# A change to a kernel

A Trainium2 kernel in raw Bass. Each change is traced through the code before it is run; then its result is given, and at the end why.

## The inputs

From the reference program:

~~~python
D_MODEL = 1024
BATCH = 1
SEQ = 256
DEPTH = 1
DEC_BATCH = 8
DEC_SEQ = 1
PAST_LEN = 1024
PAGE_SIZE = 128
GDN_HEADS = 8
GDN_DK = 128
GDN_DV = 128
CONV_WIDTH = 4
GDN_CHUNK = 64
GDN_QK_W = GDN_HEADS * GDN_DK
GDN_V_W = GDN_HEADS * GDN_DV
CONV_DIM = 2 * GDN_QK_W + GDN_V_W
MLA_HEADS = 8
Q_LORA = 512
KV_LORA = 512
QK_NOPE = 128
QK_ROPE = 64
V_HEAD = 128
MLA_V_W = MLA_HEADS * V_HEAD
ROPE_THETA = 10000.0
Q_BLOCK = 128
ATTN_SCALE = (QK_NOPE + QK_ROPE) ** -0.5
N_EXPERTS = 32
TOP_K = 4
D_EXPERT = 1024
SWIGLU_LIMIT = 7.0
SWIGLU_ALPHA = 1.702
EXPERT_BLOCK = 128
NORM_EPS = 1e-6
IN_SIZES = (CONV_DIM, GDN_V_W, GDN_HEADS, GDN_HEADS, Q_LORA, KV_LORA, QK_ROPE, D_MODEL, D_MODEL)
IN_COLS = CONV_DIM + GDN_V_W + 2 * GDN_HEADS + Q_LORA + KV_LORA + QK_ROPE + 2 * D_MODEL
kernel_name = 'hybrid_gdn_mla_moe_adaln_step'
~~~

The reference program's inputs, by name, type and shape:

~~~text
x_prompt: float32 [1, 256, 1024]
x_sample: float32 [8, 1, 1024]
c_prompt: float32 [1, 1024]
c_sample: float32 [8, 1024]
cache_kv: float32 [1, 80, 128, 512]
cache_pe: float32 [1, 80, 128, 64]
state_ssm: float32 [1, 8, 8, 128, 128]
state_conv: float32 [1, 8, 3, 3072]
page_table: int32 [8, 8]
norm_mix_w: float32 [1, 1024]
norm_ffn_w: float32 [1, 1024]
w_ada: float32 [1, 1024, 6144]
b_ada: float32 [1, 6144]
w_in: float32 [1, 1024, 7248]
conv_w: float32 [1, 3072, 4]
A_log: float32 [1, 8]
dt_bias: float32 [1, 8]
gdn_norm_w: float32 [1, 128]
w_o_gdn: float32 [1, 1024, 1024]
q_norm_w: float32 [1, 512]
kv_norm_w: float32 [1, 512]
w_uq: float32 [1, 512, 1536]
w_uk: float32 [1, 8, 512, 128]
w_uv: float32 [1, 8, 512, 128]
w_o_mla: float32 [1, 1024, 1024]
w_out: float32 [1, 1024, 1024]
w_router: float32 [1, 1024, 32]
b_router: float32 [1, 32]
w_gu: float32 [1, 32, 1024, 2048]
b_gu: float32 [1, 32, 2048]
w_dn: float32 [1, 32, 1024, 1024]
b_dn: float32 [1, 32, 1024]
w_ada_final: float32 [1024, 2048]
b_ada_final: float32 [2048]
norm_final_w: float32 [1024]
~~~

## The kernel

This version passes the check below. Parts that the changes do not touch are left out, as marked.

~~~python
from contextlib import ExitStack
import numpy as np
import concourse.bass as bass
from concourse import mybir
F32 = mybir.dt.float32
I32 = mybir.dt.int32
ALU = mybir.AluOpType
ACT = mybir.ActivationFunctionType
AX = mybir.AxisListType.X
AXY = mybir.AxisListType.XY
P = 128
D = 1024
KD = D // P
NPR = 256
NSA = 8
T = NPR + NSA
H = 8
CONVT = 3 * H
RING = 6
CH = 4096
PAGES = 8
NPHYS = 80
LORA = 4
ROPE = 64
SCALE = (128 + 64) ** -0.5
EPS = 1e-6
NEG = -1e30
NE = 32
SLOT = 64
NJ = 48
NJ1 = NJ + 1
LEVELS = 7
MOD_PRE = 7
C_ID, C_ONE, C_U, C_STR, C_PERM = 0, 128, 256, 384, 512
C_LEV = 640
C_COS = C_LEV + LEVELS * P
C_SIN = C_COS + T
C_NEG = C_SIN + T
C_IOTA = C_NEG + 384
C_J = C_IOTA + SLOT
C_J64 = C_J + NJ1
C_E = C_J64 + NJ1
C_B8 = C_E + 1
C_EPS = C_B8 + 16
C_TWO = C_EPS + 1
C_OWN = C_TWO + P
NCONST = C_OWN + NSA
S_NMIX, S_NFFN, S_NFIN = 0, 8, 16
S_NQ, S_NKV, S_NGDN = 24, 28, 32
S_BADA = 33
S_ALOG = S_BADA + 64
S_DT = S_ALOG + 8
S_BR = S_DT + 8
S_CW = S_BR + NE
S_WSM = S_CW + CONVT * 4
WSM = 16 + ROPE + 32
S_CT = S_WSM + KD * WSM
NSMALL = S_CT + KD * 32
ADA, QKV, ADA2, SSM, ZZ, CQ, CKV, UQN, UQR, UK, UV, UKT = 0, 4, 10, 22, 24, 26, 27, 28, 29, 30, 31, 32
KV_AT = (UKT + 1, UKT + 7, UKT + 13, UKT + 19)
OG, GA, GB = KV_AT[0] + 4, KV_AT[1] + 4, KV_AT[2] + 4
UV2 = KV_AT[3] + 4
OM, WO = UV2 + 1, UV2 + 3
NCH = WO + 2
assert NCH % RING == 0
def ada_chunk(i):
    return ADA + i if i < 4 else ADA2 + i - 4
def kv_chunk(b, what):
    return KV_AT[2 * (b // 4) + what] + b % 4
KV_OF = {kv_chunk(b, what): (b, what) for b in range(NSA) for what in range(2)}
def build_program(nc, t):
    ctx = ExitStack()
    with ctx:
        def sb(name, shape, dt=F32):
            return ctx.enter_context(nc.sbuf_tensor(name, shape, dt))
        def sem(name):
            return ctx.enter_context(nc.semaphore(name))
        ring = [sb(f"ring{i}", [P, CH]) for i in range(RING)]
        con = sb("con_sb", [P, NCONST])
# ... lines 80 to 86 left out
        regC = sb("regC", [P, 10240])
        pages_sb = sb("pages_sb", [1, NSA * PAGES], I32)
        banks = ctx.enter_context(nc.psum_tensor("banks", [P, 8, 512], F32))
        bank = [banks[:, i, :] for i in range(8)]
        ident = con[:, C_ID:C_ID + P]
        ones = con[:, C_ONE:C_ONE + P]
        upto = con[:, C_U:C_U + P]
        before = con[:, C_STR:C_STR + P]
# ... lines 95 to 99 left out
        wsm = small[:, S_WSM:S_WSM + KD * WSM].rearrange("p (k c) -> p k c", k=KD)
        convw = small[:, S_CW:S_CW + CONVT * 4].rearrange("p (m j) -> p m j", j=4)
        qkvT = regA[:, :].rearrange("p (m t) -> p m t", t=T)
        oG = regB
        def cut(reg, at, *shape):
            n = 1
            for s in shape:
                n *= s
            v = reg[:, at:at + n]
            if len(shape) == 2:
                v = v.rearrange("p (a b) -> p a b", b=shape[1])
            if len(shape) == 3:
                v = v.rearrange("p (a b c) -> p a b c", b=shape[1], c=shape[2])
            return v
        upad = cut(regC, 0, 3, 3 + NPR)
        sigb = cut(regC, 800, 2, T)
        sqb = cut(regC, 1400, 2, T)
        rsb = cut(regC, 2900, 2, T)
        modA = cut(regC, 2300, KD, 9)
        convp = sb("convp", [P, CONVT, 3])
        smt = cut(regC, 2500, 2, CONVT, NSA)
        mrow = sb("mrow", [P, 2, P])
        bgm = sb("bgm", [NSA, H * NSA])
        egB = sb("egB", [P, H * NSA])
        beta_tok = sb("beta_tok", [P, 3, H])
        g_tok = sb("g_tok", [P, 3, H])
        G4 = 4 * P
        AT = cut(regC, 0, 2, G4)
        Xm = cut(regC, 1024, 2, G4)
        XTm = cut(regC, 2048, 2, G4)
# ... lines 130 to 132 left out
        VB = cut(regC, 6144, 2, G4)
        KBG = cut(regC, 7168, 2, G4)
# ... lines 135 to 220 left out
        root_ready = sem("root_ready")
# ... lines 222 to 233 left out
        silu_done = sem("silu_done")
        l2sq = sem("l2sq")
        l2ss = sem("l2ss")
        l2done = sem("l2done")
# ... lines 238 to 243 left out
        def stage(name):
            if name not in names:
                names[name] = sem(name)
            return names[name]
# ... lines 248 to 253 left out
        def once(name):
            for line, steps in once_steps.items():
                if name in steps:
                    return stage(line), steps.index(name) + 1
# ... lines 258 to 290 left out
        def weights(pe, n):
            pe.wait_ge(slot_in[n % RING], arrive[n])
            return ring[n % RING][:, :].rearrange("p (k c) -> p k c", c=512)
        pe_mm = nc.tensor.matmul
        def chunk_k(n, m, k):
            return ring[n % RING][:, k * 512 + m * P:k * 512 + (m + 1) * P]
# ... lines 297 to 319 left out
        HALF = D // 2
        both = con[0:2, C_TWO:C_TWO + P]
        def number_of_items(eng):
            eng.wait_ge(*once("items_ready"))
            return eng.value_load(items[0:1, 0:1], min_val=1, max_val=NJ)
        def moe_loads(sp):
            def load(c, e):
                if c < 4:
                    src = wgu[bass.ds(e, 1), :, CH * c:CH * (c + 1)].rearrange("a p n -> p (a n)")
                    sp.dma_start(ring[c][:, :], src).then_inc(slot_in[c], 16)
                else:
                    src = wdn[bass.ds(e, 1), :, 4 * (c - 4):4 * (c - 3), :].rearrange("a p m n -> p (a m) n")
                    sp.dma_start(ring[c][:, :].rearrange("p (m n) -> p m n", m=4), src).then_inc(slot_in[c], 16)
            def load_bias(e):
                sp.dma_start(brow[0:2, :], t["biases"][bass.ds(e, 1), :, :].rearrange("a h n -> h (a n)")).then_inc(brow_in, 16)
# ... lines 335 to 337 left out
            K = number_of_items(sp)
# ... lines 339 to 346 left out
        def moe_tensor(pe):
            K = number_of_items(pe)
            def gather(n):
                pe.wait_ge(sel_new, n)
                for i, r in tok_tiles:
                    for y in range(2):
                        mm = pe_mm(bank[2][SLOT * y:SLOT * (y + 1), :], lhsT=self_[0:r, i, :],
                                   rhs=h2tok[0:r, i, 4 * y:4 * y + 4, :].rearrange("p k c -> p (k c)"),
                                   start=(i == 0), stop=(i == 2), skip_group_check=True)
                mm.then_inc(gathered, 1)
            def turn_gathered(n):
                pe.wait_ge(gtok_copied, n)
                for q in range(4):
                    mm = pe_mm(bank[3][:, P * q:P * (q + 1)], lhsT=gtok[:, P * q:P * (q + 1)], rhs=ident, start=True, stop=True)
                mm.then_inc(g_turned, 1)
            def scatter(j):
                pe.wait_ge(ytok_copied, j + 1)
                pe.wait_ge(selT_copied, j + 1)
                for q in range(4):
                    b = (6, 2)[q % 2]
                    if q >= 2:
                        pe.wait_ge(acc_added, j * 4 + q)
                    for y in range(2):
                        r = slice(SLOT * y, SLOT * (y + 1))
                        mm = pe_mm(bank[b + y][:, 0:T], lhsT=ytok[r, P * q:P * (q + 1)], rhs=selT[r, :], start=True, stop=True)
                    mm.then_inc(scattered, 1)
# ... lines 373 to 375 left out
            with pe.Fori(0, NJ) as j:
                with pe.If(j < K):
# ... lines 378 to 410 left out
                    for m in range(8):
# ... lines 412 to 422 left out
                        if m == 3:
                            mm.then_inc(moe_read, 1)
                    pe_mm(bank[5][:, :], lhsT=both, rhs=brow[0:2, 2 * HALF:3 * HALF], start=False, stop=True, skip_group_check=True).then_inc(moe_read, 1)
            scatter(K)
        def moe_scalar(act):
            A = nc.scalar.activation
            K = number_of_items(act)
# ... lines 430 to 433 left out
            with act.Fori(0, NJ) as j:
                with act.If(j < K):
                    act.wait_ge(selT_turned, j + 1)
                    A(selT[:, :], bank[4][:, 0:T], ACT.Copy).then_inc(selT_copied, 1)
                    act.wait_ge(gmin_ready, j + 1)
                    A(sgm[:, :], gmn[:, :], ACT.Sigmoid, scale=1.702).then_inc(sig_ready, 1)
                    act.wait_ge(gathered, j + 2)
                    A(gtok[:, :], bank[2][:, :], ACT.Copy).then_inc(gtok_copied, 1)
# ... lines 442 to 449 left out
        LINKS = 2
        def moe_vector(dve, link):
            V = nc.vector
            K = number_of_items(dve)
# ... lines 454 to 457 left out
            def choose(col):
                for i, r in tok_tiles:
                    ins = V.tensor_scalar(self_[0:r, i, :], iota[0:r, :], rr[0:r, i, col], None, ALU.is_equal)
                return ins
            def add(j):
                for q in range(4):
                    b = (6, 2)[q % 2]
                    dve.wait_ge(scattered, j * 4 + (q + 1))
                    pair = acc[:, q::4, :]
                    V.tensor_tensor(pair, pair, banks[:, b:b + 2, 0:T], ALU.add).then_inc(acc_added, 1)
# ... lines 468 to 471 left out
                    def after(ins):
                        n[0] += 1
                        ins.then_inc(moe_line, 1)
                        dve.wait_ge(moe_line, j * LINKS + n[0])
# ... lines 476 to 532 left out
        def _(pe):
            def sum_squares(out, sq, k):
                for i in range(k):
                    mm = pe_mm(out, lhsT=ones, rhs=sq(i), start=(i == 0), stop=(i == k - 1))
                return mm
# ... lines 538 to 540 left out
            def modulate(i, b):
                n = ada_chunk(i)
                weights(pe, n)
                for k in range(KD):
                    for q in range(4):
                        mm = pe_mm(bank[b][32 * q:32 * q + 32, 0:P], lhsT=cT[:, k, :], rhs=chunk_k(n, q, k),
                                   start=(k == 0), stop=(k == KD - 1))
                mm.then_inc(mod_ready, 1)
            def turn_mod(i, b):
                pe.wait_ge(mod_row, i + 1)
                pe_mm(bank[b][:, 0:P], lhsT=mrow[:, i % 2, :], rhs=ident, start=True, stop=True).then_inc(mod_turned, 1)
            for i in range(5):
                if i < 4:
                    if i >= 2:
                        pe.wait_ge(mod_row, i - 1)
                    modulate(i, i % 2)
                if i >= 1:
                    if i >= 3:
                        pe.wait_ge(mod_evac, i - 2)
                    turn_mod(i - 1, 2 + (i - 1) % 2)
            pe.wait_ge(h_ready, 1)
            for i, (a, b) in enumerate(((0, P), (P, NPR), (NPR, T))):
                for k in range(KD):
                    mm = pe_mm(bank[6][0:b - a, 16 * i:16 * i + 16], lhsT=hT[:, k, a:b], rhs=wsm[:, k, 0:16],
                               start=(k == 0), stop=(k == KD - 1))
            mm.then_inc(ab_ready, 1)
            for m in range(CONVT):
                n = QKV + m // 4
                weights(pe, n)
                if m >= 4:
                    pe.wait_ge(proj_evac, m - 3)
                for k in range(KD):
                    mm = pe_mm(bank[m % 4][:, 0:T], lhsT=chunk_k(n, m % 4, k), rhs=hT[:, k, :],
                               start=(k == 0), stop=(k == KD - 1))
                mm.then_inc(proj_ready, 1)
            def step_mod(i, turn):
                if i < 16:
                    pe.wait_ge(mod_row, i - 1)
                    modulate(i, i % 2)
                if turn:
                    pe.wait_ge(mod_evac, i - 2)
                    turn_mod(i - 1, 2 + (i - 1) % 2)
            pe.wait_ge(proj_evac, CONVT)
            for i in range(4, MOD_PRE):
                step_mod(i, i > 4)
            for i in range(2 * H):
                if MOD_PRE + i <= 16:
                    step_mod(MOD_PRE + i, True)
                pe.wait_ge(l2sq, i + 1)
                if i >= 2:
                    pe.wait_ge(l2done, i - 1)
                pe_mm(bank[4 + i % 2][:, 0:T], lhsT=ones, rhs=sqb[:, i % 2, :], start=True, stop=True).then_inc(l2ss, 1)
            pe.wait_ge(bg_done, 1)
            for c in range(2):
                pe_mm(bank[6][:, 64 + 16 * c:72 + 16 * c], lhsT=upto, rhs=g_tok[:, c, :], start=True, stop=True)
                pe_mm(bank[6][:, 72 + 16 * c:80 + 16 * c], lhsT=ones, rhs=g_tok[:, c, :], start=True, stop=True)
            pe.wait_ge(stage("bgm_ready"), 1)
            mm = pe_mm(bank[6][:, 96:160], lhsT=ones[0:NSA, :], rhs=bgm[0:NSA, :], start=True, stop=True)
            mm.then_inc(once("cum_ready")[0], 1)
            pe.wait_ge(l2done, 2 * H)
            for c in range(2):
                tok = slice(c * P, (c + 1) * P)
                for g in range(2):
                    for w in range(2):
# ... lines 605 to 607 left out
                        for i in range(4):
                            mm = pe_mm(bk[:, i * P:(i + 1) * P],
                                       lhsT=qkvT[:, H * (1 + w) + 4 * g + i, tok], rhs=ident,
                                       start=True, stop=True)
                        mm.then_inc(tr_ready, 1)
# ... lines 613 to 652 left out
                for g in range(2):
                    pe.wait_ge(stage("x_done"), (c + 1) * 2 * LEVELS if g == 1 else (c + 1) * 2 * LEVELS - 1)
                    for i in range(4):
                        s = slice(i * P, (i + 1) * P)
# ... lines 657 to 682 left out
            def state_product(w, g, base):
                for y in range(2):
                    for j in range(4):
                        mm = pe_mm(bank[base + y][32 * j:32 * j + 32, :], lhsT=x32[:, w * H + 4 * g + j, :],
                                   rhs=ssm_view[g][:, j, 4 * y:4 * y + 4, :].rearrange("p b v -> p (b v)"), start=True, stop=True)
                return mm
# ... lines 689 to 718 left out
            for h in range(H):
                pe.wait_ge(stage("on_sq"), h + 1)
                if h >= 2:
                    pe.wait_ge(stage("on_rs"), h - 1)
                pe_mm(bank[h % 2][:, 0:T], lhsT=ones, rhs=msq[:, h % 2, :], start=True, stop=True).then_inc(stage("on_ss"), 1)
            pe.wait_ge(stage("on_rs"), H)
            for m in range(H):
# ... lines 726 to 754 left out
            for m in range(12):
# ... lines 756 to 759 left out
                W = 1024 if m < 8 else 512
# ... lines 761 to 773 left out
            for h in range(H):
                pe.wait_ge(stage("kn_evac"), h - 3) if h >= 4 else pe.wait_ge(stage("q_evac"), 12)
                for k in range(LORA):
                    mm = pe_mm(bank[4 + h % 4][:, 0:NPR], lhsT=wk[:, k, h, :], rhs=latT[:, k, 0:NPR], start=(k == 0), stop=(k == LORA - 1))
# ... lines 778 to 788 left out
            for h in range(H + 1):
# ... lines 790 to 798 left out
                if h >= 1:
# ... lines 800 to 805 left out
                    pe.transpose(w[:, P:256], mp[j % 2][:, P:256], ident)
                    pe.transpose(w[:, 256:384], mp[j % 2][:, 256:384], ident).then_inc(stage("pa_turned"), 1)
                    pe.wait_ge(stage("pa_pcopied"), j + 1)
                    if j >= 2:
# ... lines 810 to 833 left out
            def project(first, last):
                for m in range(first, last):
# ... lines 836 to 844 left out
                    if m >= 2:
                        kind, r = (m - 2) // 8, (m - 2) % 8 + 1
                        pe.wait_ge(stage("gate_sig" if kind in (1, 2) else "out_evac"), (0, 0, 8, 8, 16)[kind] + r)
                    for k in range(KD):
                        mm = pe_mm(bank[4 + m % 2][:, 0:T], lhsT=chunk_k(n, m % 4, k), rhs=rhs[:, k, :], start=(k == 0), stop=(k == KD - 1))
                    mm.then_inc(stage("out_ready"), 1)
            for q in range(2):
# ... lines 852 to 884 left out
                for g in range(PAGES):
                    pe_mm(bank[2 + g // 4][:, P * (g % 4):P * (g % 4 + 1)], lhsT=ps_[q][:, P * g:P * (g + 1)], rhs=ident, start=True, stop=True)
                pe_mm(bank[7][0:NSA, 0:P], lhsT=ps_[q][:, 1024:1032], rhs=ident, start=True, stop=True).then_inc(stage("p_turned"), 1)
                project(16 * q + 4, 16 * q + 8)
                pe.wait_ge(stage("pT_copied"), q + 1)
# ... lines 890 to 957 left out
            pe_mm(bank[7][0:NE, 1:2], lhsT=before[0:NE, 0:NE], rhs=cntc[0:NE, 0:1], start=True, stop=True)
            pe_mm(bank[7][0:1, 2:3], lhsT=cntc[0:NE, 0:1], rhs=ones[0:NE, 0:1], start=True, stop=True).then_inc(stage("route"), 1)
            pe.wait_ge(*once("e1h_ready"))
            pe_mm(bank[7][0:1, 8:8 + NJ1], lhsT=con[0:NE, C_E:C_E + 1], rhs=e1h[0:NE, :], start=True, stop=True).then_inc(stage("route"), 1)
# ... lines 962 to 971 left out
        def _(act):
            line = [0]
            def link(ins):
                line[0] += 1
                ins.then_inc(act_line, 1)
                act.wait_ge(act_line, line[0])
            A = nc.scalar.activation
            act.wait_ge(inputs_in, 64)
            A(hT[:, :, :], xT[:, :, :], ACT.Square).then_inc(sq_ready, 1)
            def root(out, sums, scale):
                return A(out, sums, ACT.Sqrt, scale=scale, bias=con[:, C_EPS:C_EPS + 1])
            act.wait_ge(ss_ready, 1)
            act.wait_ge(*once("upad_zero"))
            root(rsb[:, 0, :], bank[4][:, 0:T], 1.0 / D).then_inc(root_ready, 1)
            def mod_rows(i, b):
                act.wait_ge(mod_ready, i + 1)
                if i >= 2:
                    act.wait_ge(mod_turned, i - 1)
                A(mrow[:, i % 2, :], bank[b][:, 0:P], ACT.Copy).then_inc(mod_row, 1)
            for i in range(4):
                mod_rows(i, i % 2)
            for m in range(CONVT + 1):
                if m < CONVT:
                    act.wait_ge(proj_ready, m + 1)
                    if m >= 3:
                        act.wait_ge(conv_done, m - 2)
                    elif m == 0:
                        act.wait_ge(*once("upad_zero"))
                    b = bank[m % 4]
                    A(samp[:, m, 3, :], b[:, NPR:T], ACT.Copy)
                    A(convp[:, m, :], b[:, NPR - 3:NPR], ACT.Copy)
                    A(upad[:, m % 3, 3:3 + NPR], b[:, 0:NPR], ACT.Copy).then_inc(proj_evac, 1)
                if m >= 1:
                    act.wait_ge(conv_done, m)
                    if m >= 3:
                        act.wait_ge(silu_done, m - 2)
                    A(sigb[:, (m - 1) % 2, 0:NPR], qkvT[:, m - 1, 0:NPR], ACT.Sigmoid).then_inc(sig_done, 1)
            act.wait_ge(stage("conv_s"), 1)
            A(smt[:, 1, :, :], smt[:, 0, :, :], ACT.Sigmoid).then_inc(sig_done, 1)
            for i in range(4, MOD_PRE):
                mod_rows(i, i % 2)
            act.wait_ge(ab_ready, 1)
            act.wait_ge(stage("ab_copied"), 1)
            A(beta_tok[:, :, :], gsc[:, 0, :, :], ACT.Sigmoid).then_inc(ab_act, 1)
            link(A(gsc[:, 2, :, :], gsc[:, 1, :, :], ACT.Abs))
            link(A(gsc[:, 2, :, :], gsc[:, 2, :, :], ACT.Exp, scale=-1.0))
            link(A(gcol[:, 0, :], small[:, S_ALOG:S_ALOG + 8], ACT.Exp))
            A(gsc[:, 2, :, :], gsc[:, 2, :, :], ACT.Ln, bias=1.0).then_inc(ab_act, 1)
            act.wait_ge(silu_done, CONVT + 1)
            for i in range(2 * H + 1):
                if i < 2 * H:
                    if i >= 2:
                        act.wait_ge(l2ss, i - 1)
                    A(sqb[:, i % 2, :], qkvT[:, i, :], ACT.Square).then_inc(l2sq, 1)
                if MOD_PRE + i < 16:
                    mod_rows(MOD_PRE + i, (MOD_PRE + i) % 2)
                if i >= 1:
                    act.wait_ge(l2ss, i)
                    if i >= 3:
                        act.wait_ge(l2done, i - 2)
                    root(rsb[:, (i - 1) % 2, :], bank[4 + (i - 1) % 2][:, 0:T], 1.0).then_inc(root_ready, 1)
            for c in range(2):
                if c == 0:
                    act.wait_ge(*once("cum_ready"))
                    A(egB[:, :], bank[6][:, 96:160], ACT.Exp).then_inc(stage("egB_ready"), 1)
                    act.wait_ge(l2done, 2 * H)
                    act.wait_ge(stage("cum_copied"), 1)
                else:
                    act.wait_ge(stage("gd_out"), 2)
                    act.wait_ge(stage("cum_copied"), 2)
                A(gcol[:, 1, :], gcol[:, 0, :], ACT.Exp).then_inc(stage("gexp"), 1)
                A(gcol[:, 4, :], gsc[:, 0, 0, :], ACT.Exp).then_inc(stage("gexp"), 1)
                A(gcol[:, 3, :], gsc[:, 0, 1, :], ACT.Exp).then_inc(stage("gexp"), 1)
                for q, (w, g) in enumerate(((0, 0), (1, 0), (0, 1), (1, 1))):
                    act.wait_ge(tr_ready, 4 * c + q + 1)
                    A((K2 if w == 0 else VB)[:, g, :], bank[2 * w + g][:, :], ACT.Copy).then_inc(tr_evac, 1)
                for g in range(2):
                    b0 = 4 - 4 * g
# ... lines 1050 to 1067 left out
            act.wait_ge(*once("x32_zero"))
            A(x32[:, :, 0:NSA], qkvT[:, :, NPR:T], ACT.Copy).then_inc(once("x32_ready")[0], 1)
            act.wait_ge(stage("sample_products"), 3)
            for j in range(4):
# ... lines 1072 to 1077 left out
            for h in range(H + 1):
                if h < H:
                    if h >= 2:
                        act.wait_ge(stage("on_ss"), h - 1)
                    A(msq[:, h % 2, :], oG[:, h, :], ACT.Square).then_inc(stage("on_sq"), 1)
                if h >= 1:
                    act.wait_ge(stage("on_ss"), h)
                    if h >= 3:
                        act.wait_ge(stage("on_rs"), h - 2)
                    root(mrs[:, (h - 1) % 2, :], bank[(h - 1) % 2][:, 0:T], 1.0 / P).then_inc(root_ready, 1)
            for m in range(H):
                act.wait_ge(stage("z_ready"), m + 1)
# ... lines 1090 to 1094 left out
            for m in range(8):
                act.wait_ge(stage("lat_ready"), m + 1)
                A((cqT if m < 4 else latT)[:, m % 4, :], bank[4 + m % 4][:, 0:T], ACT.Copy).then_inc(stage("lat_evac"), 1)
            act.wait_ge(*once("kpe_ready"))
            A(kpeT[:, :], bank[0][:, 0:T], ACT.Copy).then_inc(once("kpe_copied")[0], 1)
            act.wait_ge(stage("lat_evac"), 8)
            act.wait_ge(stage("z_gated"), H)
            for i in range(2 * LORA):
                if i >= 2:
                    act.wait_ge(stage("lss"), i - 1)
                A(msq[:, i % 2, :], (cqT if i < 4 else latT)[:, i % 4, :], ACT.Square).then_inc(stage("lsq"), 1)
                if i % LORA == LORA - 1:
                    act.wait_ge(stage("lss"), i + 1)
                    root(mrs[:, i // LORA, :], bank[2 + i // LORA][:, 0:T], 1.0 / (LORA * P)).then_inc(root_ready, 1)
            for m in range(12):
                act.wait_ge(stage("q_ready"), m + 1)
                A(qnT[:, m, :] if m < 8 else qpeT[:, m - 8, :], bank[4 + m % 4][:, 0:T], ACT.Copy).then_inc(stage("q_evac"), 1)
            for h in range(H):
                act.wait_ge(stage("kn_ready"), h + 1)
# ... lines 1114 to 1117 left out
            for h in range(H + 1):
                if h < H:
# ... lines 1120 to 1123 left out
                    A(mp[h % 2][:, 0:P], msc[h % 2][:, 0:P], ACT.Exp, bias=st[:, 2:3], scale=SCALE, accum_out=st[:, 4:5])
                    A(mp[h % 2][:, P:384], msc[h % 2][:, P:384], ACT.Exp, bias=st[:, 3:4], scale=SCALE, accum_out=st[:, 5:6]).then_inc(stage("pa_exp"), 1)
                if h >= 1:
                    j = h - 1
# ... lines 1128 to 1147 left out
            def evacuate(first, last):
                for m in range(first, last):
                    act.wait_ge(stage("out_ready"), m + 1)
                    b = bank[4 + m % 2][:, 0:T]
                    if m < 8:
                        A(yA[:, m, :], b, ACT.Copy).then_inc(stage("out_evac"), 1)
                    elif m < 16:
                        if m >= 10:
                            act.wait_ge(stage("gated"), m - 9)
                        A(gsig[:, m % 2, :], b, ACT.Sigmoid).then_inc(stage("gate_sig"), 1)
                    else:
                        A(gB[:, m - 16, :], b, ACT.Sigmoid).then_inc(stage("gate_sig"), 1)
# ... lines 1160 to 1185 left out
            act.wait_ge(stage("out_evac"), 24)
            A(msq2[:, :, :], xT[:, :, :], ACT.Square).then_inc(sq_ready, 1)
            act.wait_ge(ss_ready, 2)
            root(mrs2[:, :], bank[4][:, 0:T], 1.0 / D).then_inc(root_ready, 1)
            act.wait_ge(stored, 64)
            for i in range(6):
# ... lines 1192 to 1196 left out
            for i in range(3):
                A(ex[:, i, :], lg[:, i, :], ACT.Exp, bias=rst[:, 0, i:i + 1]).then_inc(stage("route_exp"), 1)
            moe_scalar(act)
            act.wait_ge(*once("x2_ready"))
            A(msq2[:, :, :], xT[:, :, :], ACT.Square).then_inc(sq_ready, 1)
            act.wait_ge(ss_ready, 3)
            root(mrs2[:, :], bank[0][:, 0:T], 1.0 / D).then_inc(root_ready, 1)
        @block.vector
        def _(dve):
            line = [0]
            V = nc.vector
            def link(ins):
                line[0] += 1
                ins.then_inc(dve_line, 1)
                dve.wait_ge(dve_line, line[0])
            def norm_mod(r, x, out, sc, sh, nw, rs, A9):
                link(V.scalar_tensor_tensor(A9, mod[:, sc:sc + KD, :], 1.0,
                                            small[:, nw:nw + KD].unsqueeze(2).to_broadcast([P, KD, 9]), ALU.add, ALU.mult))
                dve.wait_ge(root_ready, (1, 28, 29)[r])
                link(V.reciprocal(rs, rs))
                link(V.tensor_tensor(out, x, rs.unsqueeze(1).to_broadcast([P, KD, T]), ALU.mult))
                for k in range(KD):
                    link(V.tensor_scalar(out[:, k, 0:NPR], out[:, k, 0:NPR], A9[:, k, 0:1], mod[:, sh + k, 0:1], ALU.mult, ALU.add))
                link(V.tensor_tensor(out[:, :, NPR:T], out[:, :, NPR:T], A9[:, :, 1:9], ALU.mult))
                V.tensor_tensor(out[:, :, NPR:T], out[:, :, NPR:T], mod[:, sh:sh + KD, 1:9], ALU.add).then_inc(h_ready, 1)
                dve.wait_ge(h_ready, r + 1)
            dve.wait_ge(inputs_in, 64)
            link(V.memset(upad[:, :, 0:3], 0.0))
            link(V.memset(gsc[:, :, :, :], 0.0))
            V.memset(rsb[:, :, :], 0.0).then_inc(once("upad_zero")[0], 1)
            def mod_bias(i, b):
                dve.wait_ge(mod_turned, i + 1)
                V.tensor_tensor(mod[:, 4 * i:4 * i + 4, :], bank[b][:, 0:P].rearrange("p (m c) -> p m c", c=32)[:, :, 0:9],
                                small[:, S_BADA + 4 * i:S_BADA + 4 * i + 4].unsqueeze(2).to_broadcast([P, 4, 9]),
                                ALU.add).then_inc(mod_evac, 1)
            for i in range(4):
                mod_bias(i, 2 + i % 2)
            dve.wait_ge(mod_evac, 4)
            dve.wait_ge(*once("upad_zero"))
            norm_mod(0, xT[:, :, :], hT[:, :, :], 8, 0, S_NMIX, rsb[:, 0, :], modA[:, :, :])
            for m in range(CONVT + 1):
                if m < CONVT:
                    dve.wait_ge(proj_evac, m + 1)
                    u = upad[:, m % 3, :]
                    y = qkvT[:, m, 0:NPR]
                    link(V.tensor_scalar(y, u[:, 0:NPR], convw[:, m, 0:1], None, ALU.mult))
                    for j in range(1, 3):
                        link(V.scalar_tensor_tensor(y, u[:, j:j + NPR], convw[:, m, j:j + 1], y, ALU.mult, ALU.add))
                    V.scalar_tensor_tensor(y, u[:, 3:3 + NPR], convw[:, m, 3:4], y, ALU.mult, ALU.add).then_inc(conv_done, 1)
                if m >= 1:
                    dve.wait_ge(sig_done, m)
                    V.tensor_tensor(qkvT[:, m - 1, 0:NPR], qkvT[:, m - 1, 0:NPR], sigb[:, (m - 1) % 2, 0:NPR], ALU.mult).then_inc(silu_done, 1)
            for j in range(4):
                dst = smt[:, 0, :, :] if j == 0 else smt[:, 1, :, :]
                link(V.tensor_tensor(dst, samp[:, :, j, :], convw[:, :, j:j + 1].to_broadcast([P, CONVT, NSA]), ALU.mult))
                if j:
                    ins = V.tensor_tensor(smt[:, 0, :, :], smt[:, 0, :, :], smt[:, 1, :, :], ALU.add)
                    if j < 3:
                        link(ins)
                    else:
                        ins.then_inc(stage("conv_s"), 1)
            dve.wait_ge(sig_done, CONVT + 1)
            V.tensor_tensor(qkvT[:, :, NPR:T], smt[:, 0, :, :], smt[:, 1, :, :], ALU.mult).then_inc(silu_done, 1)
            dve.wait_ge(ab_ready, 1)
            dve.wait_ge(dve_line, line[0])
            for i, n in ((0, P), (1, P), (2, NSA)):
                link(V.tensor_copy(gsc[0:n, 0, i, :], bank[6][0:n, 16 * i:16 * i + 8]))
                ins = V.tensor_tensor(gsc[0:n, 1, i, :], bank[6][0:n, 16 * i + 8:16 * i + 16], small[0:n, S_DT:S_DT + 8], ALU.add)
                if i < 2:
                    link(ins)
                else:
                    ins.then_inc(stage("ab_copied"), 1)
            dve.wait_ge(ab_act, 2)
            link(V.tensor_scalar(gsc[:, 1, :, :], gsc[:, 1, :, :], 0.0, None, ALU.max))
            link(V.tensor_tensor(gsc[:, 1, :, :], gsc[:, 1, :, :], gsc[:, 2, :, :], ALU.add))
            dve.wait_ge(act_line, 3)
            V.scalar_tensor_tensor(g_tok[:, :, :], gsc[:, 1, :, :], -1.0, gcol[:, 0, :].unsqueeze(1).to_broadcast([P, 3, H]),
                                   ALU.mult, ALU.mult).then_inc(bg_done, 1)
            dve.wait_ge(bg_done, 1)
            V.tensor_tensor(bgm[0:NSA, :].rearrange("p (h b) -> p h b", h=H), ident[0:NSA, 0:NSA].unsqueeze(1).to_broadcast([NSA, H, NSA]),
                            g_tok[0:NSA, 2, :].unsqueeze(2).to_broadcast([NSA, H, NSA]), ALU.mult).then_inc(stage("bgm_ready"), 1)
            for i in range(4, MOD_PRE - 1):
                mod_bias(i, 2 + i % 2)
            for i in range(2 * H):
                if MOD_PRE + i <= 16:
                    mod_bias(MOD_PRE - 1 + i, 2 + (MOD_PRE - 1 + i) % 2)
                dve.wait_ge(root_ready, i + 2)
                link(V.reciprocal(rsb[:, i % 2, :], rsb[:, i % 2, :]))
                V.scalar_tensor_tensor(qkvT[:, i, :], qkvT[:, i, :], P ** -0.5 if i < H else 1.0, rsb[:, i % 2, :], ALU.mult, ALU.mult).then_inc(l2done, 1)
                dve.wait_ge(l2done, i + 1)
            dve.wait_ge(*once("cum_ready"))
            dve.wait_ge(stage("egB_ready"), 1)
            V.tensor_copy(cumc[:, :, :], bank[6][:, 64:96].rearrange("p (c e) -> p c e", c=2)).then_inc(once("cum_read")[0], 1)
            dve.wait_ge(*once("cum_read"))
            for c in range(2):
                if c == 1:
                    dve.wait_ge(stage("gd_out"), 2)
                link(V.tensor_copy(gcol[:, 0, :], cumc[:, c, 0:8]))
                link(V.tensor_copy(gsc[:, 0, 0, :], cumc[:, c, 8:16]))
                V.tensor_tensor(gsc[:, 0, 1, :], cumc[:, c, 8:16], cumc[:, c, 0:8], ALU.subtract).then_inc(stage("cum_copied"), 1)
                dve.wait_ge(stage("gexp"), 3 * c + 3)
                link(V.tensor_tensor(gcol[:, 2, :], gcol[:, 1, :], beta_tok[:, c, :], ALU.mult))
                for g in range(2):
                    b0 = 4 - 4 * g
                    hs = slice(4 * g, 4 * g + 4)
                    def heads(v):
                        return v.rearrange("p (h t) -> p h t", h=4)
                    def col(v):
                        return v.unsqueeze(2).to_broadcast([P, 4, P])
                    def row(v):
                        return v.unsqueeze(1).to_broadcast([P, 4, P])
# ... lines 1308 to 1321 left out
                    link(V.tensor_copy(heads(Xm[:, g, :]), row(ident)))
                    V.tensor_copy(heads(XTm[:, g, :]), row(ident)).then_inc(stage("prep_done"), 1)
                    dve.wait_ge(stage("prep_done"), 2 * c + g + 1)
                for lv in range(LEVELS):
# ... lines 1326 to 1356 left out
            def own_rows(g, out):
                link(V.tensor_tensor(stmp[:, :].rearrange("p (b v) -> p b v", b=NSA),
                                     banks[:, 2 * g:2 * g + 2, :].rearrange("p y (b v) -> p (y b) v", b=4), own, ALU.mult))
                return V.tensor_reduce(out, stmp[:, :].rearrange("p (b v) -> p v b", b=NSA), AX, ALU.add)
# ... lines 1361 to 1365 left out
            for g in range(2):
                link(V.tensor_tensor(vnr[:, g, :], bank[4][:, P * g:P * (g + 1)], ksr[:, g, :], ALU.subtract))
                link(V.tensor_scalar(vnr[:, g, :], vnr[:, g, :], betac[:, g:g + 1], None, ALU.mult))
                V.tensor_tensor(vnm[:, g, :].rearrange("p (b v) -> p b v", b=NSA), vnr[:, g, :].unsqueeze(1).to_broadcast([P, NSA, P]),
                                own, ALU.mult).then_inc(stage("vnm_ready"), 1)
            for u in range(4):
                g, y = u // 2, u % 2
                dve.wait_ge(stage("outer"), u + 1)
                S = ssm_view[g][:, :, 4 * y:4 * y + 4, :].rearrange("p h b v -> p h (b v)")
                V.tensor_tensor(S, S, banks[:, 4 * y:4 * y + 4, :], ALU.add).then_inc(stage("snew"), 1)
            for g in range(2):
                dve.wait_ge(stage("oss_ready"), g + 1)
                own_rows(g, ksr[:, g, :]).then_inc(stage("oss_row"), 1)
                dve.wait_ge(stage("oss_row"), g + 1)
            for h in range(H):
                dve.wait_ge(root_ready, 18 + h)
                link(V.reciprocal(mrs[:, h % 2, :], mrs[:, h % 2, :]))
                V.scalar_tensor_tensor(oG[:, h, :], oG[:, h, :], small[:, S_NGDN:S_NGDN + 1], mrs[:, h % 2, :], ALU.mult, ALU.mult).then_inc(stage("on_rs"), 1)
                dve.wait_ge(stage("on_rs"), h + 1)
            for m in range(H):
                dve.wait_ge(stage("z_sig"), m + 1)
                V.tensor_tensor(zsig[:, m % 2, :], zsig[:, m % 2, :], bank[m % 4][:, 0:T], ALU.mult).then_inc(stage("z_evac"), 1)
                dve.wait_ge(stage("z_evac"), m + 1)
                V.tensor_tensor(oG[:, m, :], oG[:, m, :], zsig[:, m % 2, :], ALU.mult).then_inc(stage("z_gated"), 1)
            def rotate(x, turned):
                link(V.tensor_tensor(rot[:, :], turned, sinT, ALU.mult))
                link(V.tensor_tensor(x, x, cosT, ALU.mult))
                return V.tensor_tensor(x, x, rot[:, :], ALU.add)
            dve.wait_ge(*once("kpe_turned"))
            rotate(kpeT[:, :], bank[1][:, 0:T]).then_inc(once("kpe_rot")[0], 1)
            for w in range(2):
                dve.wait_ge(root_ready, 26 + w)
                link(V.reciprocal(mrs[:, w, :], mrs[:, w, :]))
                for i in range(LORA):
                    v = (cqT, latT)[w][:, i, :]
                    nw = (S_NQ, S_NKV)[w] + i
                    ins = V.scalar_tensor_tensor(v, v, small[:, nw:nw + 1], mrs[:, w, :], ALU.mult, ALU.mult)
                    if i < LORA - 1:
                        link(ins)
                    else:
                        ins.then_inc(stage("lat_normed"), 1)
            dve.wait_ge(*once("kpe_rot"))
            for i in range(4):
                dve.wait_ge(stage("q_turn"), i + 1)
                rotate(qpeT[:, i, :], bank[i % 2][:, 0:T]).then_inc(stage("q_turned"), 1)
                dve.wait_ge(stage("q_turned"), i + 1)
            def normalise(j):
                dve.wait_ge(stage("pa_exp"), j + 1)
                st = mstat[:, j % 2, :]
                link(V.reciprocal(st[:, 6:8], st[:, 4:6]))
                link(V.tensor_scalar(mp[j % 2][:, 0:P], mp[j % 2][:, 0:P], st[:, 6:7], None, ALU.mult))
                V.tensor_scalar(mp[j % 2][:, P:384], mp[j % 2][:, P:384], st[:, 7:8], None, ALU.mult).then_inc(stage("pa_probs"), 1)
# ... lines 1418 to 1487 left out
            link(V.reciprocal(rst[:, 3, :], rst[:, 2, :]))
            V.tensor_tensor(gate[:, :, :], ex[:, :, :], rst[:, 3, :].unsqueeze(2).to_broadcast([P, 3, NE]), ALU.mult).then_inc(stage("sel_ready"), 1)
            dve.wait_ge(stage("route"), 1)
            link(V.tensor_copy(cntc[0:NE, 4:5], bank[7][0:NE, 0:1]))
# ... lines 1492 to 1529 left out
        def _(pool):
            pool.wait_ge(h_ready, 1)
            pool.wait_ge(silu_done, CONVT + 1)
            pool.wait_ge(proj_evac, CONVT)
            pool.dma_start(t["o_convp"], convp[:, :, :]).then_inc(stored, 16)
            pool.dma_start(t["o_convs"], samp[:, :, :, :]).then_inc(stored, 16)
            pool.wait_ge(stage("egB_ready"), 1)
            for g in range(2):
                pool.wait_ge(slot_in[(SSM + g) % RING], arrive[SSM + g])
                S = ssm_view[g].rearrange("p h b v -> p (h b) v")
                nc.gpsimd.tensor_tensor(S, S, egB[:, 32 * g:32 * g + 32].unsqueeze(2).to_broadcast([P, 32, P]), ALU.mult).then_inc(stage("decayed"), 1)
            pool.wait_ge(stage("gd_out"), 4)
            nc.gpsimd.memset(krow[:, :, :, :], 0.0)
# ... lines 1543 to 1564 left out
def wp_index(n):
    if n < SSM:
        return n
    return n - 2 - sum(c < n for c in KV_OF)
def lay_out(i):
    f = np.float32
    def cols(w, c0, n):
        w = w[:, c0:c0 + 512 * n].reshape(-1, P, n, 512)
        return w.transpose(2, 1, 0, 3).reshape(n, P, -1)
    def vec(v):
        return v.reshape(-1, P).T
# ... lines 1576 to 1592 left out
    con = np.zeros((P, NCONST), f)
# ... lines 1594 to 1598 left out
    for lv in range(LEVELS):
        b = 1 << lv
        con[:, C_LEV + lv * P:C_LEV + (lv + 1) * P] = ((n[:, None] // (2 * b) == n[None] // (2 * b))
                                                     & (n[:, None] // b % 2 == 0) & (n[None] // b % 2 == 1))
    inv = f(10000.0) ** (-np.arange(32, dtype=f) / f(32))
    pos = np.concatenate([np.arange(NPR), np.full(NSA, PAGES * P)]).astype(f)
    ang = inv[n % 32][:, None] * pos[None]
    con[:, C_COS:C_COS + T] = np.cos(ang)
    con[:, C_SIN:C_SIN + T] = np.sin(ang) * np.where(n % 64 < 32, -1, 1)[:, None]
    low = np.where(n[None] <= n[:, None], 0, NEG)
    con[:, C_NEG:C_NEG + P] = low
    con[:, C_NEG + 256:C_NEG + 384] = low
    con[:, C_IOTA:C_IOTA + SLOT] = np.arange(SLOT)
    con[:, C_J:C_J + NJ1] = np.arange(NJ1)
    con[:, C_J64:C_J64 + NJ1] = SLOT * np.arange(NJ1) + 1
    con[:, C_E] = n
    con[:, C_EPS] = EPS
    con[:, C_OWN:C_OWN + NSA] = n[:, None] % 32 == np.arange(NSA)[None]
    con[0:2, C_TWO:C_TWO + P] = np.arange(2)[:, None] == n[None] // 64
    con[:, C_B8:C_B8 + 16] = np.where(np.arange(16)[None] // 8 * 4 + n[:, None] // 32 == np.arange(16)[None] % 8, 0, NEG)
    small = np.empty((P, NSMALL), f)
    small[:, S_NMIX:S_NMIX + 8] = vec(i["norm_mix_w"])
    small[:, S_NFFN:S_NFFN + 8] = vec(i["norm_ffn_w"])
    small[:, S_NFIN:S_NFIN + 8] = vec(i["norm_final_w"])
    small[:, S_NQ:S_NQ + 4] = vec(i["q_norm_w"])
    small[:, S_NKV:S_NKV + 4] = vec(i["kv_norm_w"])
    small[:, S_NGDN:S_NGDN + 1] = vec(i["gdn_norm_w"])
    small[:, S_BADA:S_BADA + 64] = np.concatenate([vec(i["b_ada"]), vec(i["b_ada_final"])], 1)
    small[:, S_ALOG:S_ALOG + 8] = i["A_log"]
    small[:, S_DT:S_DT + 8] = i["dt_bias"]
    small[:, S_BR:S_BR + NE] = i["b_router"]
    small[:, S_CW:S_CW + CONVT * 4] = i["conv_w"][0].reshape(CONVT, P, 4).transpose(1, 0, 2).reshape(P, -1)
    kpe = w_in[:, KPE0:KPE0 + ROPE]
    small[:, S_WSM:S_WSM + KD * WSM] = np.concatenate([w_in[:, B0:B0 + 16], kpe, i["w_router"][0]],
                                                      1).reshape(KD, P, WSM).transpose(1, 0, 2).reshape(P, -1)
    c = np.concatenate([i["c_prompt"], i["c_sample"], np.zeros((23, D), f)], 0)
# ... lines 1635 to 1655 left out
OUTS = {
# ... lines 1657 to 1659 left out
def kernel(**inputs):
# ... lines 1661 to 1664 left out
    t = {k: nc.dram_tensor(k, v.shape, mybir.dt.from_np(v.dtype), kind="ExternalInput").ap() for k, v in arrays.items()}
    for k, shape in OUTS.items():
        t[k] = nc.dram_tensor(k, shape, F32, kind="ExternalOutput").ap()
    build_program(nc, t)
    r = run_bass_kernel_spmd(nc, [arrays], core_ids=[0]).results[0]
    def rows(v):
        return v.transpose(2, 1, 0).reshape(v.shape[2], -1)
# ... lines 1672 to 1680 left out
~~~

## The check

Each version is built for the chip and then run in the instruction-level simulator with its race detector on. The run must end, and the outputs must be finite and agree with the reference within bounds. A version can fail by a data race, a semaphore race, a deadlock, NaN or inf, wrong values, a read of memory that it has not written, or a refusal by the build. The simulator fills memory that was never written with NaN and refuses most reads of bytes that still belong to an earlier tile. The race detector takes semaphore waits and drains, with what follows from them, as order. Queue order serves between TensorE's matmuls and transposes, except in the row-tile case below; on another engine it does not order a compute instruction's write after an earlier compute instruction's read, whatever the distance. It also counts as data races, when nothing orders them, two engines on one PSUM bank and 32-partition quadrant, reads included; two matmuls from different row tiles of one tiling mode into one bank and quadrant; and two Pool instructions in which different Q7 cores both read or both write the same 16 partitions, the cores being counted from each operand's start partition. A wait on an engine's compute instruction covers its earlier compute instructions. Most reads of SBUF or PSUM bytes last written under another tensor's name are refused, padding included.

## Change 1, to the kernel above

~~~diff
--- before.py
+++ after.py
@@ -44,7 +44,8 @@
 C_EPS = C_B8 + 16
 C_TWO = C_EPS + 1
 C_OWN = C_TWO + P
-NCONST = C_OWN + NSA
+C_COL = C_OWN + NSA
+NCONST = C_COL + 4 * H - 1
 S_NMIX, S_NFFN, S_NFIN = 0, 8, 16
 S_NQ, S_NKV, S_NGDN = 24, 28, 32
 S_BADA = 33
@@ -114,6 +115,7 @@
         upad = cut(regC, 0, 3, 3 + NPR)
         sigb = cut(regC, 800, 2, T)
         sqb = cut(regC, 1400, 2, T)
+        sq_s = cut(regC, 1400, 2 * H, NSA)
         rsb = cut(regC, 2900, 2, T)
         modA = cut(regC, 2300, KD, 9)
         convp = sb("convp", [P, CONVT, 3])
@@ -558,6 +560,8 @@
                     if i >= 3:
                         pe.wait_ge(mod_evac, i - 2)
                     turn_mod(i - 1, 2 + (i - 1) % 2)
+            def row_sum(i):
+                return con[:, C_COL + 2 * H - 1 - i:C_COL + 4 * H - 1 - i]
             pe.wait_ge(h_ready, 1)
             for i, (a, b) in enumerate(((0, P), (P, NPR), (NPR, T))):
                 for k in range(KD):
@@ -573,6 +577,11 @@
                     mm = pe_mm(bank[m % 4][:, 0:T], lhsT=chunk_k(n, m % 4, k), rhs=hT[:, k, :],
                                start=(k == 0), stop=(k == KD - 1))
                 mm.then_inc(proj_ready, 1)
+                i = m - 3
+                if 0 <= i < 2 * H:
+                    pe.wait_ge(l2sq, i + 1)
+                    pe_mm(bank[5][0:2 * H, 0:NPR], lhsT=row_sum(i), rhs=sqb[:, i % 2, 0:NPR], start=(i == 0), stop=(i == 2 * H - 1),
+                          skip_group_check=True).then_inc(l2ss, 1)
             def step_mod(i, turn):
                 if i < 16:
                     pe.wait_ge(mod_row, i - 1)
@@ -583,13 +592,20 @@
             pe.wait_ge(proj_evac, CONVT)
             for i in range(4, MOD_PRE):
                 step_mod(i, i > 4)
+            pe.wait_ge(l2sq, 2 * H + 1)
+            for i in range(2 * H):
+                mm = pe_mm(bank[5][0:2 * H, NPR:T], lhsT=row_sum(i), rhs=sq_s[:, i, :], start=(i == 0), stop=(i == 2 * H - 1),
+                           skip_group_check=True)
+            mm.then_inc(l2ss, 1)
             for i in range(2 * H):
                 if MOD_PRE + i <= 16:
                     step_mod(MOD_PRE + i, True)
-                pe.wait_ge(l2sq, i + 1)
+                if i == 0:
+                    pe.wait_ge(stage("l2_rs"), 1)
                 if i >= 2:
                     pe.wait_ge(l2done, i - 1)
-                pe_mm(bank[4 + i % 2][:, 0:T], lhsT=ones, rhs=sqb[:, i % 2, :], start=True, stop=True).then_inc(l2ss, 1)
+                pe_mm(bank[4 + i % 2][:, 0:T], lhsT=ident[0:2 * H, i:i + 1].to_broadcast([2 * H, P]), rhs=rsb[0:2 * H, 0, :],
+                      start=True, stop=True).then_inc(l2ss, 1)
             pe.wait_ge(bg_done, 1)
             for c in range(2):
                 pe_mm(bank[6][:, 64 + 16 * c:72 + 16 * c], lhsT=upto, rhs=g_tok[:, c, :], start=True, stop=True)
@@ -1006,30 +1022,30 @@
                     if m >= 3:
                         act.wait_ge(silu_done, m - 2)
                     A(sigb[:, (m - 1) % 2, 0:NPR], qkvT[:, m - 1, 0:NPR], ACT.Sigmoid).then_inc(sig_done, 1)
+                i = m - 2
+                if 0 <= i < 2 * H:
+                    act.wait_ge(silu_done, i + 1)
+                    if i >= 2:
+                        act.wait_ge(l2ss, i - 1)
+                    A(sqb[:, i % 2, 0:NPR], qkvT[:, i, 0:NPR], ACT.Square).then_inc(l2sq, 1)
+            for i in range(4, MOD_PRE):
+                mod_rows(i, i % 2)
             act.wait_ge(stage("conv_s"), 1)
             A(smt[:, 1, :, :], smt[:, 0, :, :], ACT.Sigmoid).then_inc(sig_done, 1)
-            for i in range(4, MOD_PRE):
-                mod_rows(i, i % 2)
             act.wait_ge(ab_ready, 1)
             act.wait_ge(stage("ab_copied"), 1)
             A(beta_tok[:, :, :], gsc[:, 0, :, :], ACT.Sigmoid).then_inc(ab_act, 1)
+            act.wait_ge(silu_done, CONVT + 1)
+            act.wait_ge(l2ss, 2 * H)
+            A(sq_s[:, :, :], qkvT[:, 0:2 * H, NPR:T], ACT.Square).then_inc(l2sq, 1)
+            act.wait_ge(l2ss, 2 * H + 1)
+            A(rsb[0:2 * H, 0, :], bank[5][0:2 * H, 0:T], ACT.Sqrt, scale=1.0, bias=con[0:2 * H, C_EPS:C_EPS + 1]).then_inc(root_ready, 1)
             link(A(gsc[:, 2, :, :], gsc[:, 1, :, :], ACT.Abs))
             link(A(gsc[:, 2, :, :], gsc[:, 2, :, :], ACT.Exp, scale=-1.0))
             link(A(gcol[:, 0, :], small[:, S_ALOG:S_ALOG + 8], ACT.Exp))
             A(gsc[:, 2, :, :], gsc[:, 2, :, :], ACT.Ln, bias=1.0).then_inc(ab_act, 1)
-            act.wait_ge(silu_done, CONVT + 1)
-            for i in range(2 * H + 1):
-                if i < 2 * H:
-                    if i >= 2:
-                        act.wait_ge(l2ss, i - 1)
-                    A(sqb[:, i % 2, :], qkvT[:, i, :], ACT.Square).then_inc(l2sq, 1)
-                if MOD_PRE + i < 16:
-                    mod_rows(MOD_PRE + i, (MOD_PRE + i) % 2)
-                if i >= 1:
-                    act.wait_ge(l2ss, i)
-                    if i >= 3:
-                        act.wait_ge(l2done, i - 2)
-                    root(rsb[:, (i - 1) % 2, :], bank[4 + (i - 1) % 2][:, 0:T], 1.0).then_inc(root_ready, 1)
+            for i in range(MOD_PRE, 16):
+                mod_rows(i, i % 2)
             for c in range(2):
                 if c == 0:
                     act.wait_ge(*once("cum_ready"))
@@ -1212,7 +1228,7 @@
             def norm_mod(r, x, out, sc, sh, nw, rs, A9):
                 link(V.scalar_tensor_tensor(A9, mod[:, sc:sc + KD, :], 1.0,
                                             small[:, nw:nw + KD].unsqueeze(2).to_broadcast([P, KD, 9]), ALU.add, ALU.mult))
-                dve.wait_ge(root_ready, (1, 28, 29)[r])
+                dve.wait_ge(root_ready, (1, 13, 14)[r])
                 link(V.reciprocal(rs, rs))
                 link(V.tensor_tensor(out, x, rs.unsqueeze(1).to_broadcast([P, KD, T]), ALU.mult))
                 for k in range(KD):
@@ -1246,6 +1262,8 @@
                 if m >= 1:
                     dve.wait_ge(sig_done, m)
                     V.tensor_tensor(qkvT[:, m - 1, 0:NPR], qkvT[:, m - 1, 0:NPR], sigb[:, (m - 1) % 2, 0:NPR], ALU.mult).then_inc(silu_done, 1)
+            for i in range(4, MOD_PRE - 1):
+                mod_bias(i, 2 + i % 2)
             for j in range(4):
                 dst = smt[:, 0, :, :] if j == 0 else smt[:, 1, :, :]
                 link(V.tensor_tensor(dst, samp[:, :, j, :], convw[:, :, j:j + 1].to_broadcast([P, CONVT, NSA]), ALU.mult))
@@ -1266,6 +1284,14 @@
                     link(ins)
                 else:
                     ins.then_inc(stage("ab_copied"), 1)
+            dve.wait_ge(root_ready, 2)
+            V.reciprocal(rsb[0:2 * H, 0, :], rsb[0:2 * H, 0, :]).then_inc(stage("l2_rs"), 1)
+            for i in range(2 * H):
+                if MOD_PRE + i <= 16:
+                    mod_bias(MOD_PRE - 1 + i, 2 + (MOD_PRE - 1 + i) % 2)
+                dve.wait_ge(l2ss, 2 * H + 2 + i)
+                V.scalar_tensor_tensor(qkvT[:, i, :], qkvT[:, i, :], P ** -0.5 if i < H else 1.0, bank[4 + i % 2][:, 0:T], ALU.mult, ALU.mult).then_inc(l2done, 1)
+                dve.wait_ge(l2done, i + 1)
             dve.wait_ge(ab_act, 2)
             link(V.tensor_scalar(gsc[:, 1, :, :], gsc[:, 1, :, :], 0.0, None, ALU.max))
             link(V.tensor_tensor(gsc[:, 1, :, :], gsc[:, 1, :, :], gsc[:, 2, :, :], ALU.add))
@@ -1275,15 +1301,6 @@
             dve.wait_ge(bg_done, 1)
             V.tensor_tensor(bgm[0:NSA, :].rearrange("p (h b) -> p h b", h=H), ident[0:NSA, 0:NSA].unsqueeze(1).to_broadcast([NSA, H, NSA]),
                             g_tok[0:NSA, 2, :].unsqueeze(2).to_broadcast([NSA, H, NSA]), ALU.mult).then_inc(stage("bgm_ready"), 1)
-            for i in range(4, MOD_PRE - 1):
-                mod_bias(i, 2 + i % 2)
-            for i in range(2 * H):
-                if MOD_PRE + i <= 16:
-                    mod_bias(MOD_PRE - 1 + i, 2 + (MOD_PRE - 1 + i) % 2)
-                dve.wait_ge(root_ready, i + 2)
-                link(V.reciprocal(rsb[:, i % 2, :], rsb[:, i % 2, :]))
-                V.scalar_tensor_tensor(qkvT[:, i, :], qkvT[:, i, :], P ** -0.5 if i < H else 1.0, rsb[:, i % 2, :], ALU.mult, ALU.mult).then_inc(l2done, 1)
-                dve.wait_ge(l2done, i + 1)
             dve.wait_ge(*once("cum_ready"))
             dve.wait_ge(stage("egB_ready"), 1)
             V.tensor_copy(cumc[:, :, :], bank[6][:, 64:96].rearrange("p (c e) -> p c e", c=2)).then_inc(once("cum_read")[0], 1)
@@ -1378,7 +1395,7 @@
                 own_rows(g, ksr[:, g, :]).then_inc(stage("oss_row"), 1)
                 dve.wait_ge(stage("oss_row"), g + 1)
             for h in range(H):
-                dve.wait_ge(root_ready, 18 + h)
+                dve.wait_ge(root_ready, 3 + h)
                 link(V.reciprocal(mrs[:, h % 2, :], mrs[:, h % 2, :]))
                 V.scalar_tensor_tensor(oG[:, h, :], oG[:, h, :], small[:, S_NGDN:S_NGDN + 1], mrs[:, h % 2, :], ALU.mult, ALU.mult).then_inc(stage("on_rs"), 1)
                 dve.wait_ge(stage("on_rs"), h + 1)
@@ -1394,7 +1411,7 @@
             dve.wait_ge(*once("kpe_turned"))
             rotate(kpeT[:, :], bank[1][:, 0:T]).then_inc(once("kpe_rot")[0], 1)
             for w in range(2):
-                dve.wait_ge(root_ready, 26 + w)
+                dve.wait_ge(root_ready, 11 + w)
                 link(V.reciprocal(mrs[:, w, :], mrs[:, w, :]))
                 for i in range(LORA):
                     v = (cqT, latT)[w][:, i, :]
@@ -1613,6 +1630,7 @@
     con[:, C_J64:C_J64 + NJ1] = SLOT * np.arange(NJ1) + 1
     con[:, C_E] = n
     con[:, C_EPS] = EPS
+    con[:, C_COL:] = np.arange(4 * H - 1) == 2 * H - 1
     con[:, C_OWN:C_OWN + NSA] = n[:, None] % 32 == np.arange(NSA)[None]
     con[0:2, C_TWO:C_TWO + P] = np.arange(2)[:, None] == n[None] // 64
     con[:, C_B8:C_B8 + 16] = np.where(np.arange(16)[None] // 8 * 4 + n[:, None] // 32 == np.arange(16)[None] % 8, 0, NEG)
~~~

### Trace

1. The hunks, in order.
- Constants: `C_COL` adds 31 columns to `con`.
- `sq_s`: regC 1400..1527, shape [16, 8], over the start of `sqb` slot 0 (1400..1663).
- `row_sum(i)`: a 16-column window of `con`.
- PE projection loop: a prompt sum group into `bank[5][0:16, 0:256]`; waits `l2sq`, raises `l2ss`.
- PE: a sample sum group into `bank[5][0:16, 256:264]`, then broadcast matmuls from `rsb[0:16, 0, :]` into banks 4 and 5, behind `l2_rs` and `l2done`.
- ACT: Squares move into the convolution loop; `mod_rows(4..6)` moves ahead of the `conv_s` wait; one `sq_s` Square; one Sqrt; `mod_rows(7..15)` after the Ln.
- DVE: `root_ready` constants drop by 15; `mod_bias(4..5)` moves earlier; one reciprocal; the scaling loop moves ahead of `ab_act` and reads PSUM.
- `lay_out`: a one in column 15 of the new block.

2. Is the window right? `row_sum(i)` spans offsets 15-i to 30-i, so the one sits at local column i. For i=0 the span is 15..30, for i=7 it is 8..23 with the one at 7, for i=15 it is 0..15 with the one at 15. Row i gets head i's sum and the other rows get zero. `con` arrives under `inputs_in`, which PE inherits through `h_ready`.

3. Does the second `start=True` spoil the first group? The Trainium skill, "PSUM — Partial Sum Buffer", states that a first matmul clears the written-bits over bank and quadrant, not the data. The prompt group runs at m=3..18 and ends at i=15, before the sample group starts, and the columns are disjoint. Nothing accumulates on columns 0:256 afterwards, so the Sqrt reads intact sums. Between the group's matmuls PE writes only banks 0 to 3.

4. Was bank 5 in use earlier? The printed lines before this point use banks 0 to 4 and 6. The body that feeds `ss_ready` (538 to 540) is left out; ACT reads its result from bank 4.

5. Counts.
- `l2sq`: 16 Squares, then `sq_s` makes 17 = `2 * H + 1`.
- `l2ss`: 16, then 17, then broadcast i gives 18+i, matching `dve.wait_ge(l2ss, 2 * H + 2 + i)`; the last is 33.
- `root_ready`: 1, then 2 for the Sqrt, 3..10 for the heads, 11 and 12, 13, 14. These match `3 + h`, `11 + w`, `(1, 13, 14)`.
- Each semaphore keeps one producing engine. Uses in omitted lines cannot be checked.

6. Can the convolution loop lock? ACT trip m waits for `silu_done >= m-1`, which comes from DVE trip m-1. That trip needs `proj_evac >= m` and `sig_done >= m-1`, both from ACT trip m-1. ACT also waits for `l2ss >= m-3`, which PE gives in trip m-1, needing the Square of ACT trip m-2. PE trip m waits `l2sq >= m-2`, from ACT trip m-1, which needs only `proj_ready >= m`. At m=3 PE needs Square 0 from ACT trip 2; at m=18 Square 15 from ACT trip 17. Every edge points backward.

7. `sqb` and `qkvT` hazards. Square i rewrites slot i%2 after `l2ss >= i-1`, the matmul i-2 that read it. It reads `qkvT[:, i, 0:NPR]` after `silu_done >= i+1`. The `sq_s` Square overwrites slot 0 after `l2ss >= 16`, and all of it lies in one tensor, `regC`. The bytes read, including the sample columns behind `silu_done >= 25`, are all written first.

8. Does the modulation reorder lock? ACT `mod_rows(4)` needs `mod_ready >= 5`, given after `proj_evac >= 24`, already raised. `mod_rows(6)` needs `mod_turned >= 5`; `turn_mod(4)` needs `mod_evac >= 3`, long met. `turn_mod(5)` needs `mod_evac >= 4`, also met. DVE `mod_bias(4)` and `mod_bias(5)` then run, and `conv_s` follows. ACT proceeds to the `sq_s` Square, PE sums, and ACT takes the Sqrt.
- Later, `step_mod(8)` needs `mod_row >= 8`, from `mod_rows(7)` after the Ln. The ACT chain to there needs `ab_copied`, `l2ss >= 17` and, in `mod_rows(7)` itself, `mod_ready >= 8` from `step_mod(7)`.
- `mod_rows(9)` needs `mod_turned >= 8` from `step_mod(8)`, which needs `mod_evac >= 6`.
- PE trip i needs `l2done >= i-1` and `mod_evac >= 5+i`. DVE trip i needs `mod_turned >= 7+i` and `l2ss >= 18+i`, both from PE trip i. At i=9, `turn_mod(15)` and `mod_bias(15)` close the series.
- No cycle forms.

9. Bank conflicts after the Sqrt. Broadcast 1 overwrites bank 5, which the Sqrt read. The chain is Sqrt, `root_ready` 2, reciprocal, `l2_rs`, PE wait at i=0. Broadcast 0 overwrites bank 4, read by the first root, long ordered through `h_ready`. Broadcast i≥2 waits for `l2done >= i-1`, DVE's read of the same bank. The scaling op takes one PSUM input, which is legal.

10. `rsb` and `qkvT` writes. The Sqrt overwrites `rsb[0:16, 0]`, last read in `norm_mod`; `silu_done >= 25` is a later DVE instruction and covers it. The scaling write to `qkvT[:, i]` follows ACT's Squares through `root_ready` 2, and DVE's own sample write through `silu_done` 25, seen by ACT before the Sqrt. Later regC reuse follows `l2done >= 16`, which follows the last broadcast.

11. Row tiles. The broadcast contracts over 16 partitions from partition 0, as does `ones[0:NSA, :]` with 8, so both are row tile 0, and they target different banks. The full-height sums into bank 5 are ordered before broadcast 1 by the chain of step 9.

12. Removed waits. ACT no longer has the `l2done` waits of the old loop before reading `bank[6][:, 96:160]`. It waits `cum_ready`, which follows `bg_done` and `bgm_ready`, both later on DVE than the `ab_copied` reads of bank 6. PE's writes there are ordered by the same waits. The `gsc[:, 2]` chain still follows `ab_copied`. `gcol[:, 0]` is rewritten by DVE after `cum_ready`, which follows `bg_done`. In ACT, the `smt[:, 1]` write still waits on `conv_s`. ACT reads banks 0 and 1 in `mod_rows` after `mod_ready`, and PE rewrites them after `mod_row >= i-1`. The later transposes into banks 0 to 3 follow `l2done >= 16`, after `mod_bias(15)`, and `turn_mod(15)` waited for `mod_row >= 16`.

13. Operand legality. `lhsT=ident[0:16, i:i+1].to_broadcast([16, 128])` has a zero column step in fp32. The Trainium skill, "TensorE: Matmul & The Clock Gate", gives step limits only for fast weight load, which excludes fp32. On a zero step for a plain fp32 stationary operand the Trainium skill does not say, so this point stays open. The value, if accepted, is row i of `rsb` on all 128 partitions, which is the wanted factor. The Sqrt bias has 16 partitions like its input.

14. Weighing. No certain fault was found. The riskiest new access is broadcast 1 overwriting bank 5 after ACT's read, closed by `pe.wait_ge(stage("l2_rs"), 1)`. The remaining risks are a refusal of the stride-zero `lhsT` and an unseen `root_ready` constant in omitted lines. The forecast is a pass.

Verdict before the run: it passes the check (chance of passing: 77 in 100).

### Result

The version passed the check.

## Why change 1 passed

A near version deadlocked:

~~~text
DeadlockException: Deadlock detected!
simulate(): machine quiescent with 20 timeline(s) still parked — deadlock:
  core 0 I-2065: parked on SemWait { wait: SyncWait { sync_type: semaphore, id: 114, ant_name: Some("mod_row"), wait_mode: sem_ge_imm, wait_value: Some(5), wait_reg: None }, receive_overhead_ns: 29 }
  core 0 I-4860: parked on SemWait { wait: SyncWait { sync_type: semaphore, id: 235, ant_name: Some("conv_s"), wait_mode: sem_ge_imm, wait_value: Some(1), wait_reg: None }, receive_overhead_ns: 8 }
[cut]
~~~

From that version to this one:

~~~diff
--- before.py
+++ after.py
@@ -1029,8 +1029,8 @@
                         act.wait_ge(l2ss, i - 1)
                     A(sqb[:, i % 2, 0:NPR], qkvT[:, i, 0:NPR], ACT.Square).then_inc(l2sq, 1)
+            for i in range(4, MOD_PRE):
+                mod_rows(i, i % 2)
             act.wait_ge(stage("conv_s"), 1)
             A(smt[:, 1, :, :], smt[:, 0, :, :], ACT.Sigmoid).then_inc(sig_done, 1)
-            for i in range(4, MOD_PRE):
-                mod_rows(i, i % 2)
             act.wait_ge(ab_ready, 1)
             act.wait_ge(stage("ab_copied"), 1)
~~~

The weakest place is the order of the modulation steps across three in-order queues. The change moved `for i in range(4, MOD_PRE - 1): mod_bias(i, 2 + i % 2)` on DVE ahead of the sample convolution that raises `conv_s`. `mod_bias(4)` waits `mod_turned >= 5`, given by `turn_mod(4)`. PE reaches that only in `step_mod(5, True)`, which opens with `pe.wait_ge(mod_row, 4)`, and `turn_mod(4)` itself waits `mod_row >= 5`. The fifth increment comes from ACT's `mod_rows(4)`.

The line that keeps it right is `for i in range(4, MOD_PRE): mod_rows(i, i % 2)` standing before `act.wait_ge(stage("conv_s"), 1)`. `mod_rows(4)` then needs only `mod_ready >= 5` and `mod_turned >= 3`, neither of which depends on `conv_s`.

The near version had that loop after the wait. ACT parked on `conv_s` 1 (I-4860), PE, by the code, on `mod_row` 5 in `turn_mod(4)` (I-2065), and DVE, by the code, on `mod_turned` 5; the message is cut before any such line. In the kernel before the change ACT had the same late order, and it was safe because DVE ran `mod_bias(4)` after raising `conv_s`.

The rule comes from the code: a wait blocks everything behind it on its engine, so a producer must not stand behind a wait for an increment that its own consumer raises only after getting that product. The pass is a simulator result; the chip is not run.

The trace in hindsight. The forecast was right. Step 8 decided it: it ran `mod_rows(4)` to `mod_rows(6)` ahead of `conv_s`, though it never named that placement as what breaks the cycle; step 14 ranked bank 5 as riskiest. The counts of step 8 hold on recount. At least two statements are false without changing the verdict. Step 6 says ACT trip m-1 "needs only `proj_ready >= m`", but that trip also waits on `conv_done`, on `silu_done` and, from Square 2 on, on `l2ss >= m-4`; these waits point backward too. Step 13 says step limits are given only for fast weight load, but the page it cites also gives one for DoubleRow, which is fp8 only and does not apply here. Steps 4 and 5 rested on left-out lines (the `ss_ready` body, unseen `root_ready` uses); the pass settles both. Step 13's doubt on the zero-step `lhsT` is settled for build and simulator; on the chip it is not run.

To carry over. When a block of a cross-engine pipeline moves earlier on one engine, follow its first wait back through every producer and check that none stands, on its own queue, behind a wait that the moved block now precedes.
